# A change to a kernel

A Trainium2 kernel in raw Bass. Each change is traced through the code before it is run; then its result is given, and at the end why.

## The inputs

From the reference program:

~~~python
D_MODEL = 1024
BATCH = 1
SEQ = 1024
DEPTH = 1
N_MIXERS = 3
NORM_EPS = 1e-6
POOL_WINDOWS = (2, 4, 8, 16)
POOL_GROUPS = len(POOL_WINDOWS)
POOL_CH = D_MODEL // POOL_GROUPS
SCONV_WIDTH = 3
SSM_EXPAND = 2
SSM_D_INNER = SSM_EXPAND * D_MODEL
SSM_HEAD_DIM = 64
SSM_HEADS = SSM_D_INNER // SSM_HEAD_DIM
SSM_GROUPS = 4
SSM_STATE = 128
SSM_CONV_WIDTH = 4
SSM_CHUNK = 128
SSM_CONV_DIM = SSM_D_INNER + 2 * SSM_GROUPS * SSM_STATE
SSM_IN_DIM = SSM_D_INNER + SSM_CONV_DIM + SSM_HEADS
MOE_GROUPS = 4
MOE_EXPERTS_PER_GROUP = 8
MOE_EXPERTS = MOE_GROUPS * MOE_EXPERTS_PER_GROUP
MOE_TOP_K = 2
MOE_D_FF = 512
MOE_BLOCK = 128
N_POOL_LAYERS = len(range(0, DEPTH, N_MIXERS))
N_SCONV_LAYERS = len(range(1, DEPTH, N_MIXERS))
N_SSM_LAYERS = len(range(2, DEPTH, N_MIXERS))
kernel_name = "hybrid_pool_conv_ssd_hmoe"
_drawn_inputs = setup_inputs
def setup_inputs(seed: int = 0) -> dict:
    key = jax.random.key(seed)
    ks = jax.random.split(key, 24)
    f32 = jnp.float32
    d = D_MODEL
    def nrm(k, shape, fan_in):
        return jax.random.normal(k, shape, f32) * (fan_in ** -0.5)
    def gain(k, shape):
        return 1.0 + 0.05 * jax.random.normal(k, shape, f32)
    dt0 = jnp.exp(jax.random.uniform(ks[13], (N_SSM_LAYERS, SSM_HEADS), f32)
                  * (np.log(0.1) - np.log(0.001)) + np.log(0.001))
    dt_bias = dt0 + jnp.log(-jnp.expm1(-dt0))
    a_log = jnp.log(jax.random.uniform(ks[14], (N_SSM_LAYERS, SSM_HEADS), f32, 1.0, 16.0))
    return {
        "x": jax.random.normal(ks[0], (BATCH, SEQ, d), f32),
        "norm_mix": gain(ks[1], (DEPTH, d)),
        "norm_ffn": gain(ks[2], (DEPTH, d)),
        "norm_final": gain(ks[3], (d,)),
        "pool_w": nrm(ks[4], (N_POOL_LAYERS, POOL_GROUPS, POOL_CH, POOL_CH), POOL_CH),
        "pool_scale": gain(ks[5], (N_POOL_LAYERS, d)),
        "sconv_in_w": nrm(ks[6], (N_SCONV_LAYERS, d, 3 * d), d),
        "sconv_taps": nrm(ks[7], (N_SCONV_LAYERS, SCONV_WIDTH, d), SCONV_WIDTH),
        "sconv_out_w": nrm(ks[8], (N_SCONV_LAYERS, d, d), d),
        "ssm_in_w": nrm(ks[9], (N_SSM_LAYERS, d, SSM_IN_DIM), d),
        "ssm_conv_w": nrm(ks[10], (N_SSM_LAYERS, SSM_CONV_WIDTH, SSM_CONV_DIM), SSM_CONV_WIDTH),
        "ssm_conv_b": 0.01 * jax.random.normal(ks[11], (N_SSM_LAYERS, SSM_CONV_DIM), f32),
        "ssm_dt_bias": dt_bias,
        "ssm_a_log": a_log,
        "ssm_d": gain(ks[12], (N_SSM_LAYERS, SSM_HEADS)),
        "ssm_norm_w": gain(ks[15], (N_SSM_LAYERS, SSM_D_INNER)),
        "ssm_out_w": nrm(ks[16], (N_SSM_LAYERS, SSM_D_INNER, d), SSM_D_INNER),
        "router_group_w": nrm(ks[17], (DEPTH, d, MOE_GROUPS), d),
        "router_group_b": 0.01 * jax.random.normal(ks[18], (DEPTH, MOE_GROUPS), f32),
        "router_expert_w": nrm(ks[19], (DEPTH, d, MOE_EXPERTS), d),
        "router_expert_b": 0.01 * jax.random.normal(ks[20], (DEPTH, MOE_EXPERTS), f32),
        "expert_w_gu": nrm(ks[21], (DEPTH, MOE_EXPERTS, d, 2 * MOE_D_FF), d),
        "expert_w_down": nrm(ks[22], (DEPTH, MOE_EXPERTS, MOE_D_FF, d), MOE_D_FF),
    }
def setup_inputs(seed=0):
    import zlib
    import numpy as np
    out = dict(_drawn_inputs(seed))
    spreads = {}
    factors = {'router_group_b': 3.305, 'router_expert_b': 4.576}
    for name, (base, spread) in spreads.items():
        noise = np.random.default_rng([zlib.crc32(name.encode()), seed]).standard_normal(out[name].shape)
        drawn = base * np.exp(spread * noise) if base else spread * noise
        out[name] = __import__('jax').numpy.asarray(drawn.astype(out[name].dtype))
    for name, factor in factors.items():
        out[name] = (out[name] * factor).astype(out[name].dtype)
    return out
~~~

## The kernel

This version passes the check below. Parts that the changes do not touch are left out, as marked.

~~~python
from contextlib import ExitStack
import numpy as np
import concourse.bass as bass
from concourse import mybir
def hybrid_pool_moe(nc, x, norm_mix, norm_ffn, norm_final, pool_w, pool_scale,
                    w_rg, b_rg, w_re, b_re, w_gu, w_down, out):
    f32, f32r, bf16, f16 = mybir.dt.float32, mybir.dt.float32r, mybir.dt.bfloat16, mybir.dt.float16
    i32, u32 = mybir.dt.int32, mybir.dt.uint32
    ALU, ACT, AX = mybir.AluOpType, mybir.ActivationFunctionType, mybir.AxisListType.X
    P = 128
    TOKENS, D = x.shape[1], x.shape[2]
    TILES = TOKENS // P
    EPS = 1e-6
    WINDOWS = (2, 4, 8, 16)
    HALO = WINDOWS[-1]
    NG = w_rg.shape[2]
    E = w_re.shape[2]
    NJ = E // NG
    NL = NG + E
    K = 2
    F = w_down.shape[2]
    KD, KF = D // P, F // P
    N = 512
    OVERFLOW = K * TOKENS // P - 1
    BLOCKS = E + OVERFLOW + 1
    PAIR = 2 * D
    PER_STEP = (KD + KF) // 2
# ... lines 28 to 43 stand in the diff
    out_rows = out[0]
    normed = nc.dram_tensor("normed", [TOKENS, D], f32).ap()
    total = nc.dram_tensor("total", [TOKENS, D], f32).ap()
    ctx = ExitStack()
    with ctx:
        def sem(name):
            return ctx.enter_context(nc.semaphore(name))
        KB = 1024
        ARENA = 204 * KB
        base = (nc.sbuf_base + 31) // 32 * 32
        ctx.enter_context(nc.sbuf_tensor("arena", [P, ARENA // 4], f32))
        def at(name, shape, dt, offset):
            return nc.alloc_sbuf_tensor_at(name, shape, dt, offset=base + offset)
        def small(name, shape, dt):
            return ctx.enter_context(nc.sbuf_tensor(name, shape, dt))
        SLOT = 4 * PAIR
        raw = [at(f"raw{q}", [P, PAIR], f32, q * SLOT) for q in range(RAW)]
        w_lo = [at(f"w_lo{q}", [P, PAIR], f32r, q * SLOT) for q in range(RAW)]
        HI = RAW * SLOT
        WORK = HI + SPLIT * SLOT
        NFIN = WORK + 32 * KB
        w_hi = at("w_hi", [P, SPLIT, PAIR], f32r, HI)
        nfin = at("nfin", [P, D], f32, NFIN)
        lower = at("lower", [P, D], f32, NFIN)
        MIX_SLOT = RAW - 3
        RES_SLOT = MIX_SLOT - TILES // 2
        RW_SLOT = RES_SLOT - 3
        MIX, RES, RW = MIX_SLOT * SLOT, RES_SLOT * SLOT, RW_SLOT * SLOT
        res = at("res", [P, TILES, D], f32, RES)
        xg = at("xg", [P, XG, D], f32, WORK)
        x_hi = at("x_hi", [P, KD, P], f32r, WORK + 12 * KB)
        x_lo = at("x_lo", [P, KD, P], f32r, WORK + 16 * KB)
        silu = at("silu", [P, F], f32, WORK + 20 * KB)
        hid = at("hid", [P, F], f32, WORK + 22 * KB)
        h_hi = at("h_hi", [P, KF, P], f32r, WORK + 24 * KB)
        h_lo = at("h_lo", [P, KF, P], f32r, WORK + 26 * KB)
        ysb = at("ysb", [P, D], f32, WORK + 28 * KB)
        kept_y = [at(f"kept_y{k}", [P, D], f32, WORK + (12 + 4 * k) * KB) for k in range(IN_BANKS)]
        MAIN = E * PER_STEP
        FIRST = FREE_STEP * PER_STEP - (PER_STEP - GU_PAIRS)
# ... lines 84 to 92 stand in the diff
            raw_free.append(in_raw[r] + 1)
            hi_free.append(in_hi[h] + 1)
            loads[r] += 1
            raw_loads.append(16 * loads[r])
            in_raw[r], in_hi[h] = m, m
        end_raw = sorted(range(RAW - SPARE), key=lambda r: in_raw[r])[:TILES // 2 + 1]
        end_free = [in_raw[r] + 1 for r in end_raw]
        END_H = end_raw[TILES // 2]
        h2_hi = at("h2_hi", [P, KF, P], f32r, END_H * SLOT)
        h2_lo = at("h2_lo", [P, KF, P], f32r, END_H * SLOT + 2 * KB)
        end_junk = at("end_junk", [P, D], bf16, END_H * SLOT + 4 * KB)
        XS = 3
        xs = [at(f"xs{n}", [P, XS, D], bf16, HI + n * XS * 2 * KB) for n in range(3)]
# ... lines 106 to 180 left out
        both = tmp("both", [2 * E])
# ... lines 182 to 217 left out
        gate_all = small("gate_all", [P, BLOCKS], f32)
        gate_now = small("gate_now", [P, 1], f32)
        warm = small("warm", [P, 2], f32)
        src_all = small("src_all", [P, BLOCKS], i32)
        src_now = small("src_now", [P, XG], i32)
# ... lines 223 to 225 left out
        dst_now = small("dst_now", [P, 1], i32)
        over_e = small("over_e", [P, BINS], i32)
        n_over = small("n_over", [P, 1], i32)
        psum = ctx.enter_context(nc.psum_tensor("psum", [P, 8, N], f32))
        bank = lambda b, n=1: psum[:, b:b + n, :].rearrange("p b n -> p (b n)")
        PT, PY, NXT, LG, MISC, SLOTS = bank(0, 2), bank(2, 2), bank(4, 2), bank(6), bank(7), bank(0)
# ... lines 232 to 234 left out
        BOTH_T = MISC[0:2 * E, 2 * E:2 * E + P]
        BOTH_POS = MISC[:, 6 * E:8 * E]
        BOTH_SMALL = MISC[0:H, 8 * E:8 * E + 2 * SMALLS].rearrange("p (n c) -> p n c", n=2)
# ... lines 238 to 282 left out
        slotted = sem("slotted")
        tables_made = sem("tables_made")
        gate_of_made = sem("gate_of_made")
        gates_slotted = sem("gates_slotted")
        sort_consts = sem("sort_consts")
        permed = sem("permed")
        ordered = sem("ordered")
        order_made = sem("order_made")
        both_made = sem("both_made")
        both_done = sem("both_done")
        both_copied = sem("both_copied")
        placed = sem("placed")
# ... lines 295 to 300 stand in the diff
        over_step = sem("over_step")
        over_rows = sem("over_rows")
        over_slotted = sem("over_slotted")
        over_tables = sem("over_tables")
        over_listed = sem("over_listed")
        raw_in = [sem(f"raw_in{i}") for i in range(RAW)]
        hi_done = sem("hi_done")
        lo_done = sem("lo_done")
        pair_used = sem("pair_used")
        idx_now = sem("idx_now")
        gathered = [sem(f"gathered{i}") for i in range(XG)]
        gate_put = sem("gate_put")
# ... lines 313 to 325 left out
        late_in = [sem(f"late_in{k}") for k in range(LATE)]
# ... lines 327 to 334 left out
        def expert(s):
            swapped = {0: E - 1, E - 1: 0, 3 * NJ - 1: E - LATE, E - LATE: 3 * NJ - 1}
            return swapped.get(s, s) if isinstance(s, int) else s
        def is_small(s0):
            return FIRST_SMALL <= s0 <= LAST_SMALL and (s0 - FIRST_SMALL) % EVERY == 0
        def small_turn(q0, turn):
            return turn + (q0 - FIRST_SMALL) // EVERY
        def pair(s, j):
            if isinstance(s, int) and s == 0:
                return j
            if isinstance(s, int) and s == E:
                return PER_STEP * E - (PER_STEP - GU_PAIRS) + (j - GU_PAIRS)
            return s * PER_STEP + (j - (PER_STEP - GU_PAIRS))
        def raw_at(s0, j):
# ... lines 349 to 357 stand in the diff
                              ALU.subtract).then_inc(pw_split, 1)
        def bc(ap, axis, shape):
            return ap.unsqueeze(axis).to_broadcast(shape)
# ... lines 361 to 376 stand in the diff
        def h_split_at(s0):
            return {1: GU_PAIRS, E: PER_STEP - 1}.get(s0, 2)
        def place(m):
            s, j = next((s, j) for s in range(FREE_STEP, E + 1) for j in parts(s) if pair(s, j) == m)
            return s, s, j
        def late_tile(k):
            return xg[:, (E - LATE + k) % XG, :]
        def end_tile(i):
            return raw[end_raw[i // 2]][:, (i % 2) * D:(i % 2 + 1) * D]
        @block.sync
        def _(sp):
            def load_x(i):
# ... lines 389 to 403 left out
            def load(s, s0, j, e):
                q = raw_at(s0, j)
                src = gu_rows if j < GU_PAIRS else dn_rows
                c = j if j < GU_PAIRS else j - GU_PAIRS
                sp.dma_start(raw[q][:], src[bass.ds(e, 1), :, c * PAIR:(c + 1) * PAIR]
                             .rearrange("a p n -> (a p) n")).then_inc(raw_in[q], 16)
            def expert_of(s):
                if isinstance(s, int) and not HEAD <= s < HEAD + RANKED:
                    return expert(s)
                where = slice(s, s + 1) if isinstance(s, int) else bass.ds(s, 1)
                return sp.value_load(order[0:1, where], min_val=0, max_val=E - 1)
            def step(s, s0, turn):
                if s0 == HEAD:
                    sp.wait_ge(order_made, 1)
                e_up = expert_of(s) if s0 < E else None
                e_down = expert_of(s - 1) if s0 > 0 else None
                for j in parts(s0):
                    if isinstance(s, int) and pair(s, j) == RW_SLOT:
                        sp.wait_ge(pw_split, 2)
                    if isinstance(s, int) and RES_SLOT <= pair(s, j) < MIX_SLOT:
                        for i in (2 * (pair(s, j) - RES_SLOT), 2 * (pair(s, j) - RES_SLOT) + 1):
                            sp.wait_ge(res_made, i + 1)
                            sp.dma_start(total[i * P:(i + 1) * P, :], res[:, i, :])\
                                .then_inc(res_stored, 16)
                        sp.wait_ge(nx_made, i + 1)
                        sp.wait_ge(nx_turned, i + 1)
                        sp.wait_ge(res_stored, 16 * (i + 1))
                    if isinstance(s, int) and pair(s, j) == MIX_SLOT:
                        sp.wait_ge(mixed, TILES)
                        for g in range(XG - 1):
                            sp.wait_ge(gathered[g], 16)
                    if isinstance(s, int) and s >= FREE_STEP:
                        sp.wait_ge(pair_used, raw_free[pair(s, j)])
                    elif not (isinstance(s, int) and pair(s, j) < RAW):
                        sp.wait_ge(pair_used, pair(s, j) - RAW + 1)
                    before = pair(s0, j) - FLIGHT
# ... lines 440 to 446 stand in the diff
            sp.wait_ge(over_made, 1)
            n = sp.value_load(n_over[0:1, 0:1], min_val=0, max_val=OVERFLOW)
            def finish(turn):
                for i in range(TILES):
                    sp.wait_ge(pair_used, end_free[i // 2])
                    sp.dma_start(end_tile(i), total[i * P:(i + 1) * P, :]).then_inc(y_in[i], 16)
                for i in range(TILES):
                    sp.wait_ge(out_made, turn * TILES + i + 1)
                    sp.dma_start(out_rows[i * P:(i + 1) * P, :], end_tile(i)).then_inc(out_stored, 16)
            sp.wait_ge(y_stored, 16 * (E - LATE))
            finish(0)
            with sp.If(n):
                sp.wait_ge(out_stored, 16 * TILES)
                sp.wait_ge(late_stored, 16 * LATE)
                sp.wait_ge(over_listed, 1)
                sp.wait_ge(pair_used, MAIN)
                with sp.Fori(0, n) as v:
                    e = sp.value_load(over_e[0:1, bass.ds(v, 1)], min_val=0, max_val=E - 1)
                    for j in range(PER_STEP):
                        sp.wait_ge(pair_used, v * PER_STEP + (MAIN - PER_STEP + j + 1))
                        src = gu_rows if j < GU_PAIRS else dn_rows
                        c = j if j < GU_PAIRS else j - GU_PAIRS
# ... lines 469 to 471 left out
                sp.wait_ge(pair_used, n * PER_STEP + MAIN)
# ... lines 473 to 475 left out
            sp.wait_ge(late_stored, 16 * LATE)
        @block.gpsimd
        def _(pool):
# ... lines 479 to 511 left out
            def slot_ranks(where):
                nc.gpsimd.iota(where, [[1, 4], [4, 8], [32, 2], [H, 2]], base=0, channel_multiplier=0,
# ... lines 514 to 529 left out
            fixed = [expert(p) for p in range(HEAD)] + [expert(p) for p in range(E - LATE, E)]
            for n, e in enumerate(fixed):
                nc.gpsimd.memset(key_base[:, e:e + 1], float(STATIC * (n + 1)))
            runs = want[:, HEAD:HEAD + EVERY * SMALLS].rearrange("p (i u) -> p i u", u=EVERY)
            nc.gpsimd.iota(want[:, 0:HEAD], [[1, HEAD]], base=RANKED, channel_multiplier=0,
# ... lines 535 to 539 left out
            nc.gpsimd.memset(want[:, E - LATE - 1:E - LATE], float(RANKED - 1))
            nc.gpsimd.iota(want[:, E - LATE:E], [[1, LATE]], base=RANKED + HEAD, channel_multiplier=0,
# ... lines 542 to 553 left out
            def last_row(s, more):
                return TOKENS - 1 if isinstance(s, int) else pool.snap((s | (more * TOKENS - 1)) & (TOKENS - 1))
            def column(s):
                return slice(s, s + 1) if isinstance(s, int) else bass.ds(s, 1)
            def sources(s):
                if isinstance(s, int) and s < HEAD:
                    return src_all[:, column(expert(s))]
                return src_all[:, column(s)]
            def gather_rows(g, rows, most, slots=P):
                pool.indirect_dma_start(
                    out=xg[0:slots, g, :], out_offset=None, in_=normed[:, :],
                    in_offset=bass.IndirectOffsetOnAxis(ap=rows[0:slots].bitcast(u32), axis=0),
                    bounds_check=most, oob_is_err=False).then_inc(gathered[g], 16)
            def gather(s, g, copies, slots=P, rows=None):
                rows = sources(s) if rows is None else rows
                nc.gpsimd.tensor_copy(src_now[:, g:g + 1], rows).then_inc(idx_now, 1)
# ... lines 570 to 579 stand in the diff
                    pool.wait_ge(res_stored, 16 * TILES)
                else:
# ... lines 582 to 588 stand in the diff
                    out=total[:, :],
                    out_offset=bass.IndirectOffsetOnAxis(ap=dst_now[0:slots].bitcast(u32), axis=0),
                    in_=ysb[0:slots, :], in_offset=None,
                    bounds_check=last_row(s, 2), oob_is_err=False,
                    compute_op=ALU.add).then_inc(y_stored, 16)
            pool.wait_ge(tables_made, 1)
            for s in range(XG):
# ... lines 596 to 609 stand in the diff
                return bass.IndirectOffsetOnAxis(ap=src_all[:, column(E - LATE + k)].bitcast(u32), axis=0)
            pool.wait_ge(x_turned, E)
            pool.wait_ge(y_stored, 16 * (E - LATE))
            for k in range(LATE):
                pool.indirect_dma_start(out=late_tile(k), out_offset=None, in_=total[:, :], in_offset=late_rows(k),
                                        bounds_check=TOKENS - 1, oob_is_err=False).then_inc(late_in[k], 16)
            pool.wait_ge(out_stored, 16 * TILES)
            for k in range(LATE):
                pool.wait_ge(late_made, k + 1)
                pool.indirect_dma_start(out=out_rows[:, :], out_offset=late_rows(k), in_=late_tile(k),
                                        in_offset=None, bounds_check=TOKENS - 1, oob_is_err=False)\
                    .then_inc(late_stored, 16)
            with pool.If(n):
                pool.wait_ge(late_stored, 16 * LATE)
                pool.wait_ge(pair_used, MAIN)
                pool.wait_ge(y_copied, E - IN_BANKS)
                for k, kept in enumerate((ysb[:], kept_y[0][:], kept_y[1][:])):
# ... lines 627 to 631 left out
                    pool.wait_ge(y_stored, 16 * (E - LATE + k + 1))
# ... lines 633 to 641 left out
                with pool.Fori(0, n) as v:
                    pool.wait_ge(x_turned, v + E)
                    gather(v + E, 0, v * 2 + (2 * E - XG - 2), rows=src_all[:, column(v + E)])
                    scatter(v + E, v * 2 + (2 * E - XG - 1), v + E, further=True)
        @block.scalar
        def _(act):
# ... lines 648 to 692 left out
            def split_pair(s, s0, j, turn=0):
                q = raw_at(s0, j)
                act.wait_ge(raw_in[q], landed(pair(s0, j), turn))
                if isinstance(s, int) and s >= FREE_STEP:
                    act.wait_ge(pair_used, hi_free[pair(s, j)])
                elif not (isinstance(s, int) and pair(s, j) < SPLIT):
                    act.wait_ge(pair_used, pair(s, j) - SPLIT + 1)
# ... lines 700 to 737 left out
            def split_x_block(s, few=False):
                act.wait_ge(x_turned, s + 1)
                if few:
                    nc.scalar.activation(x_hi[:, :, 0:H], XT[:, 0:KD * H].rearrange("p (k t) -> p k t", k=KD),
# ... lines 742 to 745 left out
            def copy_lower(s, gu_end):
                act.wait_ge(pair_used, gu_end)
                act.wait_ge(hid_made, s)
                nc.scalar.activation(lower[0:H, :], GU[H:P, :], ACT.Copy).then_inc(lower_copied, 1)
# ... lines 750 to 755 left out
            def silu_block(s, gu_end, gu=GU):
                act.wait_ge(pair_used, gu_end)
                if not (isinstance(s, int) and s == 0):
                    act.wait_ge(hid_made, s)
                nc.scalar.activation(silu[:], gu[:, 0:F], ACT.Silu).then_inc(silu_done, 1)
            def silu_of_sums(s, turn):
                act.wait_ge(summed, turn + 1)
                act.wait_ge(hid_made, s)
                nc.scalar.activation(silu[0:H, :], lower[0:H, 0:F], ACT.Silu).then_inc(silu_done, 1)
# ... lines 765 to 770 left out
            def copy_y(puts, dn_end, stored, y=Y):
                act.wait_ge(pair_used, dn_end)
                act.wait_ge(gate_put, puts)
                if stored is not None:
                    act.wait_ge(y_stored, stored * 16)
                nc.scalar.activation(ysb[:], y, ACT.Identity, scale=gate_now[:]).then_inc(y_copied, 1)
            def step(s, s0, turn):
                js = parts(s0)
                for j in js:
                    if s0 == 0 and j == 0:
                        continue
                    if s0 == 1 and j < GU_PAIRS:
# ... lines 783 to 788 left out
                    if s0 > 1 and j == hidden_at(s0) and is_small(s0 - 1):
                        copy_lower(s - 1, pair(s - 1, GU_PAIRS - 1) + 1)
                        split_x_block(s)
                        silu_of_sums(s - 1, small_turn(s0 - 1, turn))
                    elif s0 > 1 and j == hidden_at(s0):
                        silu_block(s - 1, pair(s - 1, GU_PAIRS - 1) + 1)
                        if 1 < s0 < E:
                            split_x_block(s, is_small(s0))
# ... lines 797 to 801 left out
                    if s0 == E - 1 and j == h_split_at(s0):
                        act.wait_ge(pair_used, pair(s - 1, PER_STEP - 1) + 1)
                        act.wait_ge(pos_made, 1)
                        act.wait_ge(y_stored, 16 * (E - LATE))
                        col = E - LATE
                        nc.scalar.activation(ysb[:], Y, ACT.Identity, scale=gate_all[:, col:col + 1])\
# ... lines 808 to 811 left out
                    elif s0 >= 1 and j == h_split_at(s0):
                        split_h_block(s - 1, None if s0 == 1 else pair(s - 1, PER_STEP - 1) + 1)
                    if s0 < FREE_STEP:
                        split_pair(s, s0, j, turn)
                    else:
                        while split_next[0] <= min(pair(s, j) + ahead(s), MAIN - 1):
                            split_pair(*place(split_next[0]))
                            split_next[0] += 1
                    if 2 <= s0 < E - 1 and j == h_split_at(s0):
                        copy_y(s - 1, pair(s - 1, PER_STEP - 1) + 1, None if s0 == 2 else s - 2)
                    if s0 == 0 and j == GU_PAIRS - 1:
                        split_x_block(1)
                        for m in range(2):
                            split_pair(1, 1, m)
                        silu_block(0, GU_PAIRS, Y)
                        for m in (2, 3):
                            split_pair(1, 1, m)
            def final_square(i, turn):
# ... lines 830 to 836 stand in the diff
                act.wait_ge(late_sum, k + 1)
                root_mean_square(end_junk[:], late_tile(k), k, ss2, rs2).then_inc(late_square, 1)
            for i in range(4, TILES):
                final_square(i, 0)
            for k in range(LATE):
                late_squares(k)
            with act.If(n):
                act.wait_ge(pair_used, MAIN)
                for k, y in enumerate((Y, GU)):
                    kept = kept_y[k][:]
                    col = E - IN_BANKS + k
                    nc.scalar.activation(kept, y, ACT.Identity, scale=gate_all[:, col:col + 1]).then_inc(late_kept, 1)
                with act.Fori(0, n) as v:
                    first = v * PER_STEP + MAIN
                    def over_pair(j):
                        act.wait_ge(raw_in[j], v * 16 + 16 * (loads[j] + 1))
                        act.wait_ge(pair_used, first + (j - SPLIT + 1))
                        nc.scalar.activation(w_hi[:, j % SPLIT, :], raw[j][:], ACT.Copy)\
                            .then_inc(hi_done, 1)
                    split_x_block(v + E)
                    for j in range(GU_PAIRS):
                        over_pair(j)
                    silu_block(v + E, first + GU_PAIRS)
                    split_h_block(v + E, first, OVER_HT)
                    for j in range(GU_PAIRS, PER_STEP):
                        over_pair(j)
                    copy_y(v + (E - 2), first + PER_STEP, v + E, y=OVER_Y)
# ... lines 864 to 866 left out
        def _(dve):
# ... lines 868 to 904 left out
            for g, w in enumerate(WINDOWS):
                last = V.tensor_scalar(nm[:, 2 * g:2 * g + 2], MISC[:, 2 * g:2 * g + 2], 1.0 / w, None,
# ... lines 907 to 948 left out
            def low_pair(s, s0, j):
                q = raw_at(s0, j)
                dve.wait_ge(hi_done, pair(s, j) + 1)
                V.tensor_tensor(w_lo[q][:], raw[q][:], hi_at(s0, j).bitcast(f32), ALU.subtract)\
# ... lines 953 to 1022 left out
            link(V.tensor_tensor(prod[:], pick[:],
                                 MISC[:, 0:TILES * E].rearrange("p (i e) -> p i e", e=E).unsqueeze(1)
# ... lines 1025 to 1029 left out
            link(V.tensor_copy(counts[:], MISC[:, TILES * E:(TILES + 1) * E]))
            dve.wait_ge(slotted, 1)
            V.tensor_scalar(src_all[:, 0:E], SLOTS[:, 0:E], float(TOKENS), None, ALU.add)\
# ... lines 1033 to 1040 left out
                link(V.tensor_tensor(own[rows, :], key[rows, :], eye2[rows, :], ALU.mult))
                link(V.tensor_reduce(key_col[rows, :], own[rows, :], AX, ALU.add))
                V.tensor_scalar(over_them[0:E, :], key[0:E, :], key_col[0:E, :], None, ALU.is_gt)
                link(V.tensor_scalar(under[rows, :], key[rows, :], key_col[rows, :], None, ALU.is_lt))
                link(V.tensor_reduce(place_col[rows, :], under[rows, :], AX, ALU.add))
                link(V.tensor_tensor(place_two[rows, :], apart[rows, :],
                                     place_col[rows, :].to_broadcast([2 * E, 2]), ALU.add))
                V.tensor_scalar(perm[rows, 0, :], want[rows, :], place_two[rows, 0:1], None, ALU.is_equal)\
                    .then_inc(permed, 1)
                V.tensor_scalar(perm[rows, 1, :], want[rows, :], place_two[rows, 1:2], None, ALU.is_equal)
            def take_order():
                dve.wait_ge(ordered, 1)
                V.tensor_copy(order[0:1, :], ORDER[0:1, :]).then_inc(order_made, 1)
# ... lines 1054 to 1059 stand in the diff
                dve.wait_ge(both_done, 1)
# ... lines 1061 to 1067 stand in the diff
                V.tensor_copy(src_all[0:H, small_cols], BOTH_SMALL[:, 0, :])
                V.tensor_copy(gate_all[0:H, small_cols], BOTH_SMALL[:, 1, :]).then_inc(pos_made, 1)
            def overflow_count():
                link(V.tensor_tensor(counts[:], counts[:], extra[:], ALU.add))
                link(V.tensor_tensor(over[:], bc(counts[:], 2, [P, E, OVERFLOW // 2]),
                                     bc(steps7[:], 1, [P, E, OVERFLOW // 2]), ALU.is_gt))
                link(V.tensor_reduce(n_over_f[:], over[:].rearrange("p e n -> p (e n)"), AX, ALU.add))
                V.tensor_copy(n_over[:], n_over_f[:]).then_inc(over_made, 1)
            def gates():
                dve.wait_ge(g_exp, 1)
                link(V.tensor_reduce(t8[5][:], gexp[:], AX, ALU.add))
                dve.wait_ge(e_exp, 1)
                link(V.scalar_tensor_tensor(t8[6][:], t8[3][:], 1.0, t8[5][:], ALU.add, ALU.mult))
# ... lines 1081 to 1091 left out
            def overflow_tables():
# ... lines 1093 to 1136 left out
                V.tensor_scalar(src_all[:, E:E + OVERFLOW], OVER_SLOTS[:, 1:BINS], float(TOKENS), None, ALU.add)
                V.tensor_copy(gate_all[:, E:E + OVERFLOW], OVER_GATES[:, 1:BINS]).then_inc(over_tables, 1)
            def low_x(s, few=False):
                dve.wait_ge(x_hi_done, s + 1)
                if few:
                    V.tensor_tensor(x_hi[:, :, H:P], XT[:, 0:KD * H].rearrange("p (k t) -> p k t", k=KD),
                                    x_hi[:, :, 0:H].bitcast(f32), ALU.subtract).then_inc(x_split, 1)
# ... lines 1144 to 1154 left out
            def add_lower(turn):
                dve.wait_ge(lower_copied, turn + 1)
                V.tensor_tensor(lower[0:H, :], GU[0:H, :], lower[0:H, :], ALU.add).then_inc(summed, 1)
            def hidden_of_sums(s):
                dve.wait_ge(silu_done, s + 1)
                dve.wait_ge(hid_turned, s)
                V.tensor_tensor(hid[0:H, :], silu[0:H, :], lower[0:H, F:2 * F], ALU.mult).then_inc(hid_made, 1)
            def hidden(s, gu=GU):
                dve.wait_ge(silu_done, s + 1)
                if not (isinstance(s, int) and s == 0):
# ... lines 1165 to 1171 left out
            def step(s, s0, turn):
                js = parts(s0)
                for j in js:
                    if s0 == 0 and j == 0:
                        continue
                    if s0 == 1 and j < GU_PAIRS:
# ... lines 1178 to 1182 left out
                    if s0 > 1 and j == hidden_at(s0) and is_small(s0 - 1):
                        add_lower(small_turn(s0 - 1, turn))
                        low_x(s)
                        hidden_of_sums(s - 1)
                    elif s0 > 1 and j == hidden_at(s0):
                        hidden(s - 1)
                        if 1 < s0 < E:
                            low_x(s, is_small(s0))
                    if s0 == 0 and j == 1:
                        sort_experts()
                        gates()
                        take_order()
                        low_first_x()
                    if s0 == 1 and j == GU_PAIRS:
                        tables_by_expert()
# ... lines 1198 to 1204 stand in the diff
                        final_norm(3, 0)
                        low_h(s - 1, hi=h2_hi, lo=h2_lo)
                    elif s0 >= 1 and j == h_split_at(s0):
                        low_h(s - 1)
                    if s0 < FREE_STEP:
                        low_pair(s, s0, j)
                    else:
                        while low_next[0] <= min(pair(s, j) + ahead(s), MAIN - 1):
                            low_pair(*place(low_next[0]))
                            low_next[0] += 1
                    if s0 == 0 and j == GU_PAIRS - 1:
                        low_x(1)
                        low_pair(1, 1, 0)
# ... lines 1218 to 1221 left out
            def final_norm(i, turn):
                dve.wait_ge(squares3, turn * TILES + i + 1)
                link(V.reciprocal(rs[:, i:i + 1], rs[:, i:i + 1]))
                V.scalar_tensor_tensor(end_tile(i), end_tile(i), rs[:, i:i + 1], nfin[:],
                                       ALU.mult, ALU.mult).then_inc(out_made, 1)
            def late_add_copied():
                dve.wait_ge(late_in[0], 16)
                dve.wait_ge(y_copied, E - IN_BANKS)
                V.tensor_tensor(late_tile(0), ysb[:], late_tile(0), ALU.add).then_inc(late_sum, 1)
            def late_add(k, y, dn_end):
                col = E - LATE + k
                dve.wait_ge(late_in[k], 16)
                dve.wait_ge(pair_used, dn_end)
# ... lines 1235 to 1241 stand in the diff
                dve.wait_ge(late_square, k + 1)
                link(V.reciprocal(rs2[:, k:k + 1], rs2[:, k:k + 1]))
                V.scalar_tensor_tensor(late_tile(k), late_tile(k), rs2[:, k:k + 1], nfin[:],
                                       ALU.mult, ALU.mult).then_inc(late_made, 1)
            for i in range(4, TILES):
                final_norm(i, 0)
            late_add(1, Y, MAIN - GU_PAIRS // 2)
            late_add(2, GU, MAIN)
            for k in range(LATE):
                late_norm(k)
            with dve.If(n):
                overflow_tables()
                with dve.Fori(0, n) as v:
                    def over_pair(j):
                        dve.wait_ge(hi_done, v * PER_STEP + (MAIN + j + 1))
                        V.tensor_tensor(w_lo[j][:], raw[j][:],
                                        w_hi[:, j % SPLIT, :].bitcast(f32), ALU.subtract)\
                            .then_inc(lo_done, 1)
                    low_x(v + E)
                    for j in range(GU_PAIRS):
# ... lines 1262 to 1264 left out
                    for j in range(GU_PAIRS, PER_STEP):
# ... lines 1266 to 1269 left out
        def _(pe):
# ... lines 1271 to 1273 left out
            nc.tensor.transpose(MISC[:, 0:KD], nm_rows[:], ident[0:KD, 0:KD]).then_inc(nm_turned, 1)
# ... lines 1275 to 1324 left out
            def keep_warm(n, where=PY):
                for _ in range(n):
                    mm(where[:, 0:P], ident[:], ident[:], start=True, stop=True)
            keep_warm(8, LG)
            pool_tile(0)
            keep_warm(8, LG)
            for i in range(TILES):
                if i >= 1:
                    turn_tile(i - 1)
                if i == 1:
                    keep_warm(3, LG)
# ... lines 1336 to 1344 left out
            keep_warm(4)
            logits_tile(TILES - 1)
            keep_warm(24)
            pe.wait_ge(chosen_made, 1)
            flat = chosen[:].rearrange("p i e -> p (i e)")
            mm(MISC[:, 0:(TILES + 1) * E], tri[:], flat, start=True, stop=False)
            for i in range(TILES):
                last = mm(MISC[:, (i + 1) * E:(TILES + 1) * E].rearrange("p (i e) -> p i e", e=E), ones[:],
# ... lines 1353 to 1355 left out
            keep_warm(4)
# ... lines 1357 to 1394 left out
            def slot_gates():
                pe.wait_ge(gate_of_made, 1)
                for n in range(KT):
                    for m in range(3):
                        last = mm(MISC[:, 0:E], is_row[:, n, :], gate_of[m][:, n, :],
                                  start=(n == 0 and m == 0), stop=(n == KT - 1 and m == 2))
                last.then_inc(gates_slotted, 1)
            def turn_x(s, g, landed, few=False):
                pe.wait_ge(gathered[g], landed)
                if not (isinstance(s, int) and s == 0):
                    pe.wait_ge(x_split, s)
                if few:
                    nc.tensor.transpose(XT[:, 0:P], every(xg[:, g, :], KD, 0), ident[:])
                    for c in range(1, KD):
                        last = nc.tensor.transpose(XT[:, c * H:(c + 1) * H],
                                                   every(xg[0:H, g, :], KD, c), ident[0:H, 0:H])
                    last.then_inc(x_turned, 1)
                    return
                for c in range(KD):
                    last = nc.tensor.transpose(XT[:, c * P:(c + 1) * P],
                                               every(xg[:, g, :], KD, c), ident[:])
                    if isinstance(s, int) and s == 0 and c == KD // 2 - 1:
                        last.then_inc(half_x_turned, 1)
                last.then_inc(x_turned, 1)
            def turn_h(s, turned=HT):
                pe.wait_ge(hid_made, s + 1)
                if not (isinstance(s, int) and s == 0):
# ... lines 1422 to 1425 left out
            def gu_pair(s, j, q, b_hi, b_lo, few=False):
                if isinstance(s, int) and s == 0:
                    if j == 0:
                        pe.wait_ge(half_x_split, 1)
                    if j == GU_PAIRS // 2:
# ... lines 1431 to 1434 left out
                if j == 0:
                    pe.wait_ge(x_split, s + 1)
                    if not (isinstance(s, int) and s == 1):
                        pe.wait_ge(hid_made, s)
                pe.wait_ge(lo_done, q + 1)
                if few:
                    few_products(GU, x_hi, 2 * j, KD, b_hi, b_lo).then_inc(pair_used, 1)
                else:
                    products(GU, x_hi, x_lo, 2 * j, KD, b_hi, b_lo).then_inc(pair_used, 1)
            def dn_pair(s, j, q, b_hi, b_lo, y=Y, copied=None, hi=h_hi, lo=h_lo):
                if j == 0:
                    pe.wait_ge(h_split, s + 1)
                    if not (isinstance(s, int) and s in (0, E - 1)):
# ... lines 1448 to 1455 stand in the diff
                for j in parts(s0):
                    b_hi, b_lo = hi_at(s0, j), w_lo[raw_at(s0, j)][:]
                    if j < GU_PAIRS:
                        gu_pair(s, j, pair(s, j), b_hi, b_lo, is_small(s0))
                    if j == 0 and is_small(s0 - 1):
                        turn_h(s - 1)
                    if j == (GU_PAIRS // 2 - 1 if s0 == 0 else GU_PAIRS - 2) and s0 < E - 1:
                        turn_x(s + 1, (s0 + 1) % XG, turn * 16 + 16 * ((s0 + 1) // XG + 1),
                               is_small(s0 + 1))
                    if j >= GU_PAIRS and s0 == E:
                        dn_pair(s - 1, j - GU_PAIRS, pair(s, j), b_hi, b_lo, GU, hi=h2_hi, lo=h2_lo)
                    elif j >= GU_PAIRS:
# ... lines 1468 to 1480 stand in the diff
                pe.wait_ge(over_rows, 1)
                pe.wait_ge(late_kept, IN_BANKS)
                for i in range(KT):
                    mm(OVER_SLOTS[:, 0:BINS], over_row[:, i, :], over_at[:, i, :], start=(i == 0), stop=(i == KT - 1))
                for i in range(KT):
                    for m in range(3):
                        last = mm(OVER_GATES[:, 0:BINS], over_row[:, i, :], over_gate[m][:, i, :],
                                  start=(i == 0 and m == 0), stop=(i == KT - 1 and m == 2))
                last.then_inc(over_slotted, 1)
                with pe.Fori(0, n) as v:
                    turn_x(v + E, 0, v * 16 + 16 * ((E - 1) // XG + 2))
                    for j in range(GU_PAIRS):
                        gu_pair(v + E, j, v * PER_STEP + (MAIN + j), w_hi[:, j % SPLIT, :], w_lo[j][:])
                    turn_h(v + E, OVER_HT)
                    for j in range(GU_PAIRS, PER_STEP):
                        dn_pair(v + E, j - GU_PAIRS, v * PER_STEP + (MAIN + j), w_hi[:, j % SPLIT, :], w_lo[j][:], OVER_Y, v + (E - IN_BANKS))
_INS = ["x", "norm_mix", "norm_ffn", "norm_final", "pool_w", "pool_scale", "router_group_w",
        "router_group_b", "router_expert_w", "router_expert_b", "expert_w_gu", "expert_w_down"]
def kernel(**inputs):
# ... lines 1500 to 1503 left out
    for name in _INS:
        a = np.ascontiguousarray(inputs[name])
        arrays[f"in_{name}"] = a
        args.append(nc.dram_tensor(f"in_{name}", a.shape, mybir.dt.from_np(a.dtype), kind="ExternalInput").ap())
# ... lines 1508 to 1511 left out
~~~

## The check

Each version is built for the chip and then run in the instruction-level simulator with its race detector on. The run must end, and the outputs must be finite and agree with the reference within bounds. A version can fail by a data race, a semaphore race, a deadlock, NaN or inf, wrong values, a read of memory that it has not written, or a refusal by the build. The simulator fills memory that was never written with NaN and refuses most reads of bytes that still belong to an earlier tile. The race detector takes semaphore waits and drains, with what follows from them, as order. Queue order serves between TensorE's matmuls and transposes, except in the row-tile case below; on another engine it does not order a compute instruction's write after an earlier compute instruction's read, whatever the distance. It also counts as data races, when nothing orders them, two engines on one PSUM bank and 32-partition quadrant, reads included; two matmuls from different row tiles of one tiling mode into one bank and quadrant; and two Pool instructions in which different Q7 cores both read or both write the same 16 partitions, the cores being counted from each operand's start partition. A wait on an engine's compute instruction covers its earlier compute instructions. Most reads of SBUF or PSUM bytes last written under another tensor's name are refused, padding included.

## Change 1, to the kernel above

~~~diff
--- before.py
+++ after.py
@@ -28,16 +28,16 @@
     GU_PAIRS = KD // 2
     RAW, SPLIT, XG = 18, 3, 3
     FLIGHT = 4
-    UNROLL = 3
-    PEEL = 7
     H = P // 2
     FIRST_SMALL, LAST_SMALL, EVERY = 6, 27, 3
     SMALLS = (LAST_SMALL - FIRST_SMALL) // EVERY + 1
     HEAD = 4
     RANKED = E - HEAD - 3
     LATE, IN_BANKS = 3, 2
-    FREE_STEP = E - 10
-    SPARE = 5
+    FREE_STEP = HEAD
+    GIVEN = {HEAD: 3, E - 10: 2}
+    SPARE = sum(GIVEN.values())
+    LEAD = [0] * 5 + [1, 1, 1, 2] + [1, 1, 2] * 6 + [1, 2, 3, 4, 4, 4]
     gu_rows = w_gu[0].rearrange("e (p k) f -> e p (k f)", k=KD)
     dn_rows = w_down[0].rearrange("e (p k) d -> e p (k d)", k=KF)
     x_rows = x[0]
@@ -84,9 +84,8 @@
         raw_of, hi_of, raw_free, hi_free, raw_loads = [], [], [], [], []
         in_raw, in_hi, loads = [-1] * RAW, [-1] * SPLIT, [0] * RAW
         for m in range(MAIN):
-            if m == FIRST:
-                in_hi += in_raw[RAW - SPARE:]
-                in_raw = in_raw[:RAW - SPARE]
+            for _ in range(next((n for s, n in GIVEN.items() if m == s * PER_STEP - (PER_STEP - GU_PAIRS)), 0)):
+                in_hi.append(in_raw.pop())
             r, h = (in_raw.index(min(in_raw)), in_hi.index(min(in_hi))) if m >= FIRST else (m % RAW, m % SPLIT)
             raw_of.append(r)
             hi_of.append(h)
@@ -295,6 +294,7 @@
         pos_made = sem("pos_made")
         lower_copied = sem("lower_copied")
         summed = sem("summed")
+        gates_made = sem("gates_made")
         res_stored = sem("res_stored")
         over_made = sem("over_made")
         over_consts = sem("over_consts")
@@ -349,9 +349,9 @@
             return raw_of[pair(s0, j)]
         def hi_at(s0, j):
             h = hi_of[pair(s0, j)]
-            return w_hi[:, h, :] if h < SPLIT else w_lo[RAW - SPARE + h - SPLIT][:]
+            return w_hi[:, h, :] if h < SPLIT else w_lo[RAW - 1 - (h - SPLIT)][:]
         def ahead(s0):
-            return min(max(0, (s0 - FREE_STEP) // 2), 4)
+            return LEAD[s0]
         def pw_low(eng, h):
             half = slice(h * KD // 2, (h + 1) * KD // 2)
             eng.tensor_tensor(pw_lo[:, half, :], pw[:, half, :], pw_hi[:, half, :].bitcast(f32),
@@ -361,16 +361,11 @@
         def by_k(ap):
             return ap.rearrange("p (k i) -> p k i", k=K)
         def landed(q, turn):
-            return turn * (16 * UNROLL * PER_STEP // RAW) + raw_loads[q]
+            return raw_loads[q]
         def parts(s0):
             return [j for j in range(PER_STEP) if (j < GU_PAIRS or s0 > 0) and (j >= GU_PAIRS or s0 < E)]
-        def main_steps(eng, step, last=E + 1 - FREE_STEP):
-            for s in range(PEEL):
-                step(s, s, 0)
-            with eng.Fori(0, (E + 1 - PEEL - last) // UNROLL) as i:
-                for u in range(PEEL, PEEL + UNROLL):
-                    step(i * UNROLL + u, u, i)
-            for s in range(E + 1 - last, E + 1):
+        def main_steps(step):
+            for s in range(E + 1):
                 step(s, s, 0)
         def hidden_at(s0):
             return GU_PAIRS if s0 == E else 0
@@ -440,7 +435,7 @@
                     if before >= 0:
                         sp.wait_ge(raw_in[raw_of[before]], landed(before, turn))
                     load(s, s0, j, e_up if j < GU_PAIRS else e_down)
-            main_steps(sp, step)
+            main_steps(step)
             sp.wait_ge(hid_made, LAST_SMALL + 1)
             sp.dma_start(nfin[:], norm_final.rearrange("(a d) -> a d", a=1).to_broadcast([P, D]))\
                 .then_inc(nfin_in, 16)
@@ -570,10 +565,11 @@
                 pool.wait_ge(idx_now, copies)
                 gather_rows(g, src_now[:, g:g + 1], last_row(s, 1), slots)
             def scatter(s, copies, before, further=False, slots=P):
+                col = column(expert(s) if isinstance(s, int) and s == 0 else s)
                 def put_gates():
-                    nc.gpsimd.tensor_copy(gate_now[:], gate_all[:, column(s)]).then_inc(gate_put, 1)
+                    nc.gpsimd.tensor_copy(gate_now[:], gate_all[:, col]).then_inc(gate_put, 1)
                 if isinstance(s, int) and s == 0:
-                    pool.wait_ge(pos_made, 1)
+                    pool.wait_ge(gates_made, 1)
                 if not further:
                     put_gates()
                 if isinstance(s, int) and s == 0:
@@ -582,7 +578,7 @@
                     pool.wait_ge(y_stored, before * 16)
                 if further:
                     put_gates()
-                nc.gpsimd.tensor_copy(dst_now[:], src_all[:, column(s)]).then_inc(idx_now, 1)
+                nc.gpsimd.tensor_copy(dst_now[:], src_all[:, col]).then_inc(idx_now, 1)
                 pool.wait_ge(idx_now, copies)
                 pool.wait_ge(y_copied, s - 1 if further else s + 1)
                 pool.indirect_dma_start(
@@ -596,14 +592,15 @@
                 gather_rows(s, src_all[:, column(expert(s))], TOKENS - 1)
             def step(s, s0, turn):
                 if s0 < E - XG:
+                    if s0 == 1:
+                        scatter(0, 2, 0)
+                        pool.wait_ge(pos_made, 1)
                     pool.wait_ge(x_turned, s + 1)
-                    if s0 == HEAD - XG:
-                        pool.wait_ge(pos_made, 1)
-                    gather(s + XG, s0 % XG, s * 2 if s0 else 1, H if is_small(s0 + XG) else P)
-                if 0 < s0 <= E - LATE:
+                    gather(s + XG, s0 % XG, 3 if s0 == 1 else s * 2 if s0 else 1, H if is_small(s0 + XG) else P)
+                if 1 < s0 <= E - LATE:
                     scatter(s - 1, s * 2 + 1 if s0 < E - XG else E - XG + s, s - 1,
                             slots=H if is_small(s0 - 1) else P)
-            main_steps(pool, step, 2 + 4 * UNROLL)
+            main_steps(step)
             pool.wait_ge(over_made, 1)
             n = pool.value_load(n_over[0:1, 0:1], min_val=0, max_val=OVERFLOW)
             def late_rows(k):
@@ -830,7 +827,7 @@
                 act.wait_ge(y_in[i], 16 * (turn + 1))
                 root_mean_square(end_junk[:], end_tile(i), i, ss, rs).then_inc(squares3, 1)
             split_next = [FIRST]
-            main_steps(act, step)
+            main_steps(step)
             act.wait_ge(over_made, 1)
             n = act.value_load(n_over[0:1, 0:1], min_val=0, max_val=OVERFLOW)
             def late_squares(k):
@@ -1054,6 +1051,7 @@
                 V.tensor_scalar(extra[:], PLACES, float(SMALLS), float(H), ALU.is_lt, ALU.mult)
             def tables_by_expert():
                 dve.wait_ge(gates_slotted, 1)
+                V.tensor_copy(gate_all[:, 0:E], MISC[:, 0:E]).then_inc(gates_made, 1)
                 V.tensor_copy(both[:, 0:E], src_all[:, 0:E])
                 V.tensor_copy(both[:, E:2 * E], MISC[:, 0:E]).then_inc(both_made, 1)
             def turned_tables():
@@ -1061,7 +1059,8 @@
                 V.tensor_copy(both_turned[0:2 * E, :], BOTH_T).then_inc(both_copied, 1)
             def tables_by_step():
                 dve.wait_ge(placed, 1)
-                dve.wait_ge(idx_now, 1)
+                dve.wait_ge(idx_now, 2)
+                dve.wait_ge(gate_put, 1)
                 small_cols = slice(FIRST_SMALL, LAST_SMALL + 1, EVERY)
                 V.tensor_copy(src_all[:, 0:E], BOTH_POS[:, 0:E])
                 link(V.tensor_copy(gate_all[:, 0:E], BOTH_POS[:, E:2 * E]))
@@ -1198,7 +1197,7 @@
                         overflow_count()
                     if s0 == 1 and j == GU_PAIRS + 1:
                         turned_tables()
-                    if s0 == 2 and j == 1:
+                    if s0 == 2 and j == 0:
                         tables_by_step()
                     if s0 == E and j == h_split_at(s0):
                         late_add_copied()
@@ -1235,7 +1234,7 @@
                 V.scalar_tensor_tensor(late_tile(k), y, gate_all[:, col:col + 1], late_tile(k),
                                        ALU.mult, ALU.add).then_inc(late_sum, 1)
             low_next = [FIRST]
-            main_steps(dve, step)
+            main_steps(step)
             dve.wait_ge(over_made, 1)
             n = dve.value_load(n_over[0:1, 0:1], min_val=0, max_val=OVERFLOW)
             def late_norm(k):
@@ -1448,8 +1447,9 @@
                         pe.wait_ge(y_copied, s if copied is None else copied)
                 pe.wait_ge(lo_done, q + 1)
                 products(y, hi, lo, 2 * j, KF, b_hi, b_lo).then_inc(pair_used, 1)
+            keep_warm(12)
             order_experts()
-            keep_warm(13)
+            keep_warm(4)
             turn_x(0, 0, 16)
             slot_gates()
             def step(s, s0, turn):
@@ -1468,13 +1468,13 @@
                         dn_pair(s - 1, j - GU_PAIRS, pair(s, j), b_hi, b_lo)
                     if s0 == 1 and j == 1:
                         turn_h(0)
-                    if s0 == 1 and j == GU_PAIRS - 1:
+                    if s0 == 1 and j == GU_PAIRS - 2:
                         turn_tables()
-                    if s0 == 2 and j == 0:
+                    if s0 == 1 and j == GU_PAIRS:
                         place_tables()
                     if not is_small(s0) and 0 < s0 < E and j == GU_PAIRS:
                         turn_h(s)
-            main_steps(pe, step)
+            main_steps(step)
             pe.wait_ge(over_made, 1)
             n = pe.value_load(n_over[0:1, 0:1], min_val=0, max_val=OVERFLOW)
             with pe.If(n):
~~~

### Trace

1. Hunks in order.
- Constants: the loop constants go; FREE_STEP 22→4; GIVEN {4:3, 22:2}; SPARE stays 5; new table LEAD.
- Slot planner: raw slots are popped into `in_hi` at two points.
- New semaphore `gates_made`.
- `hi_at` maps h to `w_lo[RAW-1-(h-SPLIT)]`; `ahead` reads LEAD; `landed` loses its turn term; `main_steps` becomes fully static.
- Pool: `scatter(0)` uses column expert(0) and gates_made, moved ahead of the pos_made wait.
- DVE: extra copy into gate_all; tables_by_step waits idx_now 2 and gate_put 1, and moves to (2,0).
- PE: keep_warm 13 becomes 12+4 around order_experts; turn_tables moves to (1,2), place_tables to (1,4).

2. Numbers: E=32, PER_STEP=6, GU_PAIRS=4, MAIN=192. FIRST=4*6-2=22=pair(4,0). LEAD has 5+4+18+6=33 entries, indices 0..32, which covers every step. `place(m)` searches s from 4, so m≥22 is found.

3. Planner at m=22. in_raw is 18..21 for slots 0..3 and 4..17 for the rest; in_hi is 21,19,20. Three pops append 17,16,15 (raws 17,16,15) as h=3,4,5. `hi_at` gives w_lo[17], w_lo[16], w_lo[15]: matches. m=22 takes raw 4 and h=5, with hi_free 16. The previous w_lo[15] reader is pair 15, and pair_used 16 covers it. At m=130 (22*6-2), raw slots have run as (m-18)%15, so raw 14 holds pair 122 and raw 13 holds 121. They become h=6,7, i.e. w_lo[14], w_lo[13]. The minimum is 121, so m=130 waits pair_used 122. Closed.

4. Could the mixed or residual data under slots 13..17 still be live when these slots serve as hi? Slots 11..17 were each loaded as pairs 11..17 after the res_stored, mixed and gathered waits, and hi_free follows the PE read of those pairs. Names are consistent: ACT writes w_lo, DVE reads it through bitcast, PE reads w_lo. Closed.

5. Does the lead deadlock? From pair 22 on there are six hi buffers, so splitting m needs about m-6 used. PE at (s,4) runs its down product, then turn_h(s), which needs hidden(s), issued by DVE at (s+1,0). Before that, ACT must split (s,5)+L, needing (s,5)+L-6 used. L=2 needs (s,1); L=4 needs (s,3); PE has both before turn_h(s). ACT then reaches the h split at (s+1,2) after splitting (s+1,1)+L; for L=4 that is (s+1,5), needing (s,5) with six buffers, which waits only for hid and lo already supplied, and eight buffers exist by then. Small steps place turn_h at (s+1,0), after gu_pair(s+1,0), whose x_split and hid_made come from DVE (s+1,0). No cycle.

6. Raw loads: 15 slots, then 13. Splitting p+4 needs pair p-9 used. `sp.wait_ge(pair_used, raw_free[...])` and the FLIGHT wait only look backwards. raw_loads is cumulative per slot, so dropping the turn term is right when s is always an int.

7. Final slots: after 130, m=136+k lands in raw k%13; 179..183 land in raws 4..8, so END_H=8. All such addresses derive from end_raw and end_free. The wait before h2_hi is written, and where the overflow tables lie, are in omitted lines; the printed sp overflow path waits `out_stored` and `late_stored` before reloading raws 4 and 5.

8. PE (1,2) turn_tables now waits for both_made from DVE (1,4). Can DVE get there? Its low pairs (1,0)..(1,3) need hi for pair 7, which needs pair_used 5, i.e. PE (1,0), already issued. hidden(0) needs only step 0. gates_slotted precedes step 0. So both_made arrives. The new gate_all copy reads MISC before the both_made instruction, and a wait on that covers it, so PE's write into bank 7 is ordered.

9. PE (1,4) place_tables waits for both_copied from DVE (1,5). DVE must pass low_h(0) and low_pair(1,4). The first needs hid_turned from PE (1,1). The second needs pair 8 split, pair_used 6, i.e. PE (1,1). turned_tables itself needs both_done from PE (1,2). PE's dn_pair at (1,4) needs lo_done 9, which that low pair gives. No cycle. DVE's BOTH_T read is ordered before PE writes BOTH_POS by both_copied. The body of place_tables is left out.

10. DVE (2,0) waits placed, idx_now 2, gate_put 1. Pool: s0=0 gather(3) makes idx_now 1; s0=1 scatter(0) waits gates_made, puts the gate (gate_put 1), waits res_stored 16*8, copies dst_now (idx_now 2), and only then waits y_copied 1. res_stored needs SP at pairs 11..14, where SP has no pair_used wait since they are below RAW. So DVE is released. hidden(1) comes earlier in the same j=0 branch, so turn_h(1) is not blocked. ACT copy_y at (2,2) gives y_copied 1 with gate_put 1 already present, then Pool waits pos_made and gathers 4. PE needs it at (3,2). Closed.

11. Rewriting src_all: Pool's two copies are covered by idx_now 2. The three first gathers read their offsets from it as well; PE waited gathered[0] before step 0, gathered[1] in step 0 and gathered[2] in turn_x(2) at (1,2), before placed. DVE's own read into `both` is covered through both_made. gate_all: first write → gates_made → Pool read → gate_put → DVE rewrite. Ordered without queue order.

12. Values: expert(0)=31, and in the expert-ordered table column 31 is step 0's gate and rows. Later scatters follow pos_made and use step columns. Counts: gather at s0=1 is copy 3; s0=2 uses 4 and 5; s0=28 uses 56 and 57; s0=29 uses 29+29=58. All match. gate_now is next overwritten after `y_copied` ≥ 1.

13. keep_warm(12) writes PY on PE, following the same warm writes earlier in the printed code. The four after order_experts are a subset of the old thirteen. No new reader of PY appears between.

14. Static SP steps make 50 value_loads for steps 4..28 (up and down) against 26 static and 6 in the loop before. Whether the register pool holds them rests on the builder, not on a printed line; it remains a residual risk. One more semaphore is against the 256 on the core in the Trainium skill (overview page), of which some are reserved.

15. Weighing: no cycle, unordered access or wrong index follows from the printed lines. The riskiest new access is the rewrite of gate_all and src_all while Pool uses the expert-ordered copy; `dve.wait_ge(idx_now, 2)` with `dve.wait_ge(gate_put, 1)` closes it. Residual risks are register use and omitted overflow placement. Forecast: the version passes.

Verdict before the run: it passes the check (chance of passing: 77 in 100).

### Result

The version passed the check. It also gave the right result on a Trainium2 chip.

## Why change 1 passed

A near version failed with a data race:

~~~text
PsumBankConflict: PSUM bank conflict (core 0): PE WRITE(psum) and the earlier DVE READ(psum) both use PSUM bank 7, partitions 0-31, and nothing orders them: the earlier instruction is DVE instruction #178 and engine PE is only synchronized with DVE instructions through #177.
Prior Instruction I-4247 : DVE TensorCopy out=[dt.float32@gate_all_set:[[48, 128], [1, 32]]] in=[dt.float32@psum_set+3584:[[4096, 128], [1, 32]]]  update:S[gates_made]++1
[cut]
~~~

From that version to this one:

~~~diff
--- before.py
+++ after.py
@@ -1052,7 +1052,7 @@
             def tables_by_expert():
                 dve.wait_ge(gates_slotted, 1)
+                V.tensor_copy(gate_all[:, 0:E], MISC[:, 0:E]).then_inc(gates_made, 1)
                 V.tensor_copy(both[:, 0:E], src_all[:, 0:E])
                 V.tensor_copy(both[:, E:2 * E], MISC[:, 0:E]).then_inc(both_made, 1)
-                V.tensor_copy(gate_all[:, 0:E], MISC[:, 0:E]).then_inc(gates_made, 1)
             def turned_tables():
                 dve.wait_ge(both_done, 1)
~~~

The easiest place to break is PSUM bank 7. `V.tensor_copy(gate_all[:, 0:E], MISC[:, 0:E])` adds a DVE read there, and PE later writes the turned tables into `BOTH_T`, a slice of the same `MISC`.

What protects it is that the new copy stands before the copy that carries `both_made`. The check's stated rule is that a wait on an engine's compute instruction covers its earlier compute instructions, so PE's wait on `both_made` also covers the new read.

In the near version that copy stood after the `both_made` copy. The message gives it as DVE #178 and says PE is synchronized only through #177, likely the `both_made` copy. PE's write, likely the one in `turn_tables()`, whose body is left out, then had nothing ordering it after the read. The PSUM page of the Trainium skill also asks for guarding by bank and quadrant, so different columns would not help.

The later rewrite of `gate_all` and `src_all` is held back by `dve.wait_ge(idx_now, 2)` and `dve.wait_ge(gate_put, 1)`. The first `idx_now` increment comes from Pool's gather at step 0; the second, and the `gate_put` one, come from `scatter(0, 2, 0)` before it waits on `y_copied`, so DVE is released without a cycle.

The trace in hindsight. The forecast was right. Step 8 decided it: it placed the new MISC read before the `both_made` instruction and said a wait on that covers it, which is the exact difference from the near version. Step 15 ranked the `gate_all` rewrite as riskier, yet the near version broke at step 8's place.

Step 14 is false in "26 static and 6 in the loop before". Before the change the peeled steps 4 to 6 made 5 loads and steps 22 to 29 made 15, so 20 static and 6 in the loop, 26 in all.

The pass settles step 14's doubt about registers. Steps 7, 8 and 9 leaned on left-out bodies for the overflow placement, `turn_tables()` and `place_tables()`.

To carry over. When a change adds a read of a PSUM bank next to an instruction whose semaphore releases another engine's write to that bank, check that the read stands before, or on, the instruction that increments the semaphore.
